# A change to a kernel

A Trainium2 kernel in raw Bass for eight cores. Each change is traced through the code before it is run; then its result is given, and at the end why.

## The inputs

From the reference program:

~~~python
D_MODEL = 1024
BATCH = 1
SEQ = 1024
DEPTH = 1
HEAD_DIM = 64
ATTN_WIDTH = D_MODEL // 2
CONV_WIDTH = D_MODEL - ATTN_WIDTH
N_Q_HEADS = ATTN_WIDTH // HEAD_DIM
N_KV_HEADS = 2
GQA_GROUP = N_Q_HEADS // N_KV_HEADS
KV_WIDTH = N_KV_HEADS * HEAD_DIM
WINDOW = 128
BLOCK = 128
ROT_DIM = HEAD_DIM // 4
ROPE_THETA = 500000.0
CONV_W = 3
D_FF = 2816
N_MOD = 9
LN_EPS = 1e-5
DN_ALPHA = (2.0 * DEPTH) ** 0.25
DN_BETA = (8.0 * DEPTH) ** -0.25
IN_WIDTH = ATTN_WIDTH + 2 * KV_WIDTH + 3 * CONV_WIDTH
kernel_name = "hybrid_swa_sink_shortconv_macaron_deepnorm_adaln"
_drawn_inputs = setup_inputs
def setup_inputs(seed: int = 0) -> dict:
    key = jax.random.key(seed)
    ks = jax.random.split(key, 20)
    nrm = lambda k, shape, s: jax.random.normal(k, shape, jnp.float32) * s
    L, D = DEPTH, D_MODEL
    x = jax.random.normal(ks[0], (BATCH, SEQ, D), jnp.float32)
    c = jax.random.normal(ks[1], (BATCH, D), jnp.float32)
    offsets = jax.random.randint(ks[2], (BATCH, 1), 0, 1024, dtype=jnp.int32)
    positions = offsets + jnp.arange(SEQ, dtype=jnp.int32)[None, :]
    return {
        "x": x,
        "c": c,
        "positions": positions,
        "w_ada": nrm(ks[3], (L, D, N_MOD * D), 0.1 * D ** -0.5),
        "b_ada": nrm(ks[4], (L, N_MOD * D), 0.01),
        "ffn1_w_gate_up": nrm(ks[5], (L, D, 2 * D_FF), D ** -0.5),
        "ffn1_w_down": nrm(ks[6], (L, D_FF, D), DN_BETA * D_FF ** -0.5),
        "ln1_g": 1.0 + nrm(ks[7], (L, D), 0.02),
        "ln1_b": nrm(ks[8], (L, D), 0.02),
        "w_in": nrm(ks[9], (L, D, IN_WIDTH), D ** -0.5),
        "conv_w": nrm(ks[10], (L, CONV_W, CONV_WIDTH), CONV_W ** -0.5),
        "attn_sinks": nrm(ks[11], (L, N_Q_HEADS), 1.0),
        "w_out": nrm(ks[12], (L, D, D), DN_BETA * D ** -0.5),
        "ln2_g": 1.0 + nrm(ks[13], (L, D), 0.02),
        "ln2_b": nrm(ks[14], (L, D), 0.02),
        "ffn2_w_gate_up": nrm(ks[15], (L, D, 2 * D_FF), D ** -0.5),
        "ffn2_w_down": nrm(ks[16], (L, D_FF, D), DN_BETA * D_FF ** -0.5),
        "ln3_g": 1.0 + nrm(ks[17], (L, D), 0.02),
        "ln3_b": nrm(ks[18], (L, D), 0.02),
    }
def setup_inputs(seed=0):
    import zlib
    import numpy as np
    out = dict(_drawn_inputs(seed))
    spreads = {}
    factors = {'b_ada': 5.093,
     'attn_sinks': 8.0,
     'ln2_g': 2.714,
     'ln2_b': 2.839,
     'ln3_g': 2.878,
     'ln3_b': 2.903}
    for name, (base, spread) in spreads.items():
        noise = np.random.default_rng([zlib.crc32(name.encode()), seed]).standard_normal(out[name].shape)
        drawn = base * np.exp(spread * noise) if base else spread * noise
        out[name] = __import__('jax').numpy.asarray(drawn.astype(out[name].dtype))
    for name, factor in factors.items():
        out[name] = (out[name] * factor).astype(out[name].dtype)
    return out
~~~

## The kernel

This version passes the check below. Parts that the changes do not touch are left out, as marked.

~~~python
from contextlib import ExitStack
import numpy as np
import concourse.bass as bass
import concourse.mybir as mybir
from concourse.alu_op_type import AluOpType as ALU
F32 = mybir.dt.float32
F32R = mybir.dt.float32r
I32 = mybir.dt.int32
ACT = mybir.ActivationFunctionType
AXX = mybir.AxisListType.X
CORES = 8
P = 128
D = 1024
SEQ = 1024
KT = D // P
HALF = 512
D_FF = 2816
CHUNK = 256
FC = D_FF // CHUNK
FT = CHUNK // P
HEAD_DIM = 64
N_HEADS = 8
PAIRS = N_HEADS // 2
HEAD_ORDER = [h for j in range(PAIRS) for h in (j, j + PAIRS)]
ATTN_W = 512
CONV_W = 512
KV_W = 128
# ... lines 28 to 30 left out
CH = CONV_W // P
# ... lines 32 to 34 left out
ALPHA = 2.0 ** 0.25
# ... lines 36 to 45 left out
OWN, HALO = 0, 1
TOK = (slice(P, 2 * P), slice(0, P))
PIECE = 1024
GU = 4
PER_CHUNK = GU + FT
MIX0 = PER_CHUNK * FC
Q_P = MIX0
KV_P = Q_P + 4
B_P = KV_P + 2
U_P = (B_P + 4, B_P + 8)
C_P = (B_P + 6, B_P + 10)
OUT_P = B_P + 12
# ... lines 58 to 71 stand in the diff
HALVES_OF = [2, 3, 2, 3, 2, 3, 2, 3, 3, 3, 0]
LOADED_STRIPS = 17
# ... lines 74 to 90 left out
    at, out = FIRST_HALVES, []
# ... lines 92 to 96 left out
HALVES = half_ranges()
# ... lines 98 to 100 left out
G2 = 2 * FC
def release_table():
    out, parts = {}, []
# ... lines 104 to 108 left out
    for c in range(FC):
        n0, before = PER_CHUNK * c, [PER_CHUNK * c - FT] if c else []
        if c + 1 < FC:
            chunk(n0, 2 * c + 1, before)
# ... lines 113 to 119 stand in the diff
    out |= {Q_P + 3: ("q", 1), KV_P + 1: ("kv", 2), C_P[0] + 1: ("uc", 2), B_P + 3: ("b", 1), C_P[1] + 1: ("uc", 4),
            OUT_P + KT - 1: ("out", 1)}
# ... lines 122 to 125 left out
    return out | {n: ("part", i + 1) for i, n in enumerate(parts)}
QUARTERS = 4 * (len(STRIPS) - LOADED_STRIPS)
# ... lines 128 to 134 stand in the diff
            q += 1
    assert q == N_PIECES + QUARTERS
# ... lines 137 to 143 stand in the diff
    return slot_at(PLACE[n])
def raw_before(n):
    return max((i for i in range(PLACE[n]) if slot_at(i) == raw_slot(n)), default=None)
# ... lines 147 to 160 stand in the diff
    with ExitStack() as ctx:
        def sb(name, shape, dt=F32):
            return ctx.enter_context(nc.sbuf_tensor(name, shape, dt))
        def sem(name):
            return ctx.enter_context(nc.semaphore(name))
        raw = sb("raw", [P, RAW_SLOTS, PIECE])
        w_hi = sb("w_hi", [P, SPLIT_SLOTS, PIECE], F32R)
        w_lo = sb("w_lo", [P, SPLIT_SLOTS, PIECE], F32R)
        arena = sb("arena", [P, STRIP_SLOTS * STRIP])
        h_hi = sb("h_hi", [P, KT, 2 * P], F32R)
        h_lo = sb("h_lo", [P, KT, 2 * P], F32R)
        x = [sb("x_own", [P, D]), sb("x_halo", [P, D])]
        gate_row = sb("gate_row", [P, 3, D])
# ... lines 174 to 178 left out
        a_hi = sb("a_hi", [P, 2, FT, P], F32R)
        a_lo = sb("a_lo", [P, 2, FT, P], F32R)
# ... lines 181 to 188 left out
        affine = sb("affine", [P, 3, 2, KT])
# ... lines 190 to 198 left out
        def raw_place(n):
            i = raw_slot(n) - RAW_SLOTS
            return raw[:, i + RAW_SLOTS, :] if i < 0 else arena[:, PIECE * i:PIECE * (i + 1)]
        used = [0]
        def scratch(n):
            used[0] += n
            assert used[0] <= STRIP_SLOTS * STRIP
            return arena[:, used[0] - n:used[0]]
        q_sb = scratch(ATTN_W)
        kv_sb = scratch(2 * 2 * KV_W).rearrange("p (t n) -> p t n", t=2)
# ... lines 209 to 228 stand in the diff
            return (probs, late_probs)[j // 2][:, j % 2]
# ... lines 230 to 235 left out
        def down_banks(g):
            first = 2 if g >= G2 or g % 2 == HALO else 0
            return bank[first:first + 2]
        sum_bank = bank[7]
        q_bank, kv_bank, qT_bank, kT_bank, attn_bank, b_bank, bT_bank = (bank[i] for i in (4, 5, 0, 1, 5, 4, 6))
        out_banks = bank[2:4]
# ... lines 242 to 248 left out
        s_raw = [sem(f"piece_loaded{i}") for i in range(WIDE_SLOTS)]
        s_strip = [sem(f"strip_loaded{i}") for i in range(STRIP_SLOTS)]
        s_hi = sem("piece_hi")
        s_lo_v = sem("piece_lo_by_vector")
        s_lo_p = sem("piece_lo_by_gpsimd")
        s_part = sem("first_piece_of_a_product_used")
# ... lines 255 to 268 left out
        s_table = sem("rope_tables_ready")
# ... lines 270 to 275 stand in the diff
        s_tr = sem("product_transposed")
        s_ahi = sem("act_hi_ready")
        s_alo = sem("act_ready")
        s_down = sem("down_done")
        s_dhalf = sem("first_half_before_ln_done")
        s_norm = sem("halves_normalised")
        s_q = sem("q_done")
        s_kv = sem("kv_done")
        s_qc = sem("q_copied")
# ... lines 285 to 292 left out
        s_p = sem("probs_ready")
# ... lines 294 to 300 stand in the diff
        s_z = sem("z_ready")
        s_b = sem("b_done")
# ... lines 303 to 310 stand in the diff
        s_store = sem("rows_stored")
# ... lines 312 to 317 stand in the diff
            else:
                eng.wait_ge(s_mod, MOD_COUNT[i])
        block = ctx.enter_context(nc.Block())
        @block.sync
        def _(sp):
# ... lines 323 to 333 stand in the diff
                sp.dma_start(raw_place(n), t["weights"][PLACE[n]]).then_inc(s_raw[raw_slot(n)], 16)
            def load_half(m):
                before = m - STRIP_SLOTS
                if before >= 0:
                    sp.wait_ge(s_acc, acc_count(4 * (before + 1)))
                sp.dma_start(strip_slot(m), t["strips"][m].rearrange("p (k n) -> p k n", n=HALF)
                             ).then_inc(s_strip[m % STRIP_SLOTS], 16)
            sp.dma_start(cols[:], t["cols"][:, :]).then_inc(s_cols, 16)
# ... lines 342 to 354 left out
            load_piece(3)
            for n in range(GU, PER_CHUNK):
# ... lines 357 to 368 stand in the diff
                sp.dma_start(out[:, HALF * i:HALF * (i + 1)], x[OWN][:, HALF * i:HALF * (i + 1)]).then_inc(s_done, 16)
            sp.wait_ge(s_done, 32)
        @block.tensor
        def _(pe):
            def three(ps, st_hi, st_lo, mv_hi, mv_lo, first, last):
                pe.matmul(ps, st_hi, mv_hi, start=first, stop=False)
# ... lines 375 to 381 stand in the diff
                             first, last)
            def turn_rows(step):
                stage, tile, half = step
# ... lines 385 to 387 left out
                else:
                    pe.wait_ge(s_norm, {(1, OWN): 0, (1, HALO): 2, (2, OWN): 4}[stage, tile] + half + 1)
# ... lines 390 to 431 left out
            def turn_product(g):
                pe.wait_ge(s_prod, g + 1)
                if g >= 1:
                    pe.wait_ge(s_alo, g)
                for f in range(FT):
                    mm = pe.transpose(prodT_bank(g)[:, f, :], prod[:, g % 2, P * f:P * f + P], ident[:])
                mm.then_inc(s_tr, 1)
# ... lines 439 to 482 left out
            for c in range(1, FC):
# ... lines 484 to 495 left out
                else:
                    down(halo - 2)
# ... lines 498 to 513 stand in the diff
                    mm.then_inc(s_part, 1)
            def kv(tile):
                pe.wait_ge(s_prod, 2 * FC)
                if tile == HALO:
# ... lines 518 to 527 stand in the diff
                        mm.then_inc(s_part, 1)
# ... lines 529 to 577 stand in the diff
                elif j == 2:
                    pe.wait_ge(s_msk, 2)
                for h in range(2):
                    r = slice(HEAD_DIM * h, HEAD_DIM * (h + 1))
                    mm = pe.matmul(score_banks[:, h, 2 * P * (j % 2):2 * P * (j % 2 + 1)], qT[r, j, :], kT[r, :], start=True, stop=True)
                mm.then_inc(s_score, 1)
            def turn_probs(j):
                pe.wait_ge(s_p, j + 1)
                if j >= 2:
                    pe.wait_ge(s_pTc, j - 1)
                for h in range(2):
                    for k in range(2):
                        at = 2 * P * h + P * k
                        mm = pe.transpose(bank[j % 2][:, at:at + P], probs_of(j)[:, h, P * k:P * k + P], ident[:])
                mm.then_inc(s_pT, 1)
            def values(j):
                pe.wait_ge(s_pTc, j + 1)
                for h in range(2):
                    for k, tile in enumerate((HALO, OWN)):
                        v0 = KV_W + HEAD_DIM * h
                        mm = pe.matmul(attn_bank[HEAD_DIM * h:HEAD_DIM * (h + 1), P * j:P * j + P],
                                       kv_sb[:, tile, v0:v0 + HEAD_DIM], probsT[:, j % 2, h, k, :], start=k == 0, stop=k == 1)
                mm.then_inc(s_pv, 1)
            def turn_b():
                pe.wait_ge(s_bc, 1)
                pe.wait_ge(s_z, 3)
                for i in range(CH):
# ... lines 605 to 621 stand in the diff
                b = (bank[7], b_bank)[i % 2] if ln == 1 else (bank[0], bank[1])[i % 2]
# ... lines 623 to 638 stand in the diff
                    if k == 1:
                        pe.wait_ge(s_z, CH)
                    norm_row(k - 1, 1)
            for k in range(split, KT):
                mm = project(k, 0)
            mm.then_inc(s_dhalf, 1)
            for k in range(split, KT):
                project(k, 1).then_inc(s_out if k == KT - 1 else s_part, 1)
# ... lines 647 to 671 left out
            down(g)
        @block.scalar
# ... lines 674 to 684 stand in the diff
                    act.wait_ge(s_prod, g - 1)
                act.activation(sg[:, g % 2, :], gu_bank(g)[:, 0:CHUNK], ACT.Silu).then_inc(s_sg, 1)
            def act_hi(g):
# ... lines 688 to 695 stand in the diff
                e = H_STEPS.index(step)
                act.wait_ge(s_tx, e + 1)
                if stage == 0:
# ... lines 699 to 711 stand in the diff
                stage = strip // 6
                factor = 1.0 if stage == 1 else 0.5
                if i == 4:
                    act.wait_ge(s_h, 4)
                act.activation(gate_row[:, stage, HALF * (strip % 2):HALF * (strip % 2 + 1)], sum_bank[:], ACT.Identity,
                               bias=half_c[:, stage % 2:stage % 2 + 1], scale=factor).then_inc(s_gate, 1)
# ... lines 718 to 758 left out
            first_products(HALVES[0])
            for n in range(PER_CHUNK + GU, 2 * PER_CHUNK):
# ... lines 761 to 767 stand in the diff
                silu(own)
                act_hi(halo - 2)
# ... lines 770 to 774 left out
                if c + 1 < FC:
# ... lines 776 to 781 left out
                    first_products(HALVES[c][2:])
                    hi(n + 4)
# ... lines 784 to 797 stand in the diff
                act.wait_ge(s_kv, tile + 1)
# ... lines 799 to 809 stand in the diff
            def copy_u(i):
# ... lines 811 to 817 stand in the diff
                for h in range(2):
                    act.activation(probs_of(j)[:, h, :], probs_of(j)[:, h, :], ACT.Exp, bias=s[:, 2 + h:3 + h],
                                   accum_out=s[:, 6 + h:7 + h])
                act.activation(s[:, 8:10], s[:, 4:6], ACT.Exp).then_inc(s_exp, 1)
            def copy_probsT(j):
# ... lines 823 to 825 left out
# ... lines 826 to 866 stand in the diff
# ... lines 867 to 879 left out
        def _(dve):
            chain = [0]
            def step(ins, wait=True):
                ins.then_inc(s_chain, 1)
                chain[0] += 1
                if wait:
# ... lines 886 to 893 stand in the diff
                i = m // 2
                dve.wait_ge(s_strip[m % STRIP_SLOTS], 16 * (m // STRIP_SLOTS + 1))
                part, a = strip_slot(m), acc[:, i % 2, :]
# ... lines 897 to 905 left out
            def late_products(q):
                n, i = N_PIECES + q, LOADED_STRIPS + q // 4
                part, a = raw_place(n).rearrange("p (k n) -> p k n", n=HALF), acc[:, i % 2, :]
                dve.wait_ge(s_raw[raw_slot(n)], 16 * raw_count(n))
                for k in range(2):
                    kt = 2 * (q % 4) + k
                    c = cond[:, kt:kt + 1]
                    if kt == 0:
                        dve.tensor_scalar(a, part[:, k, :], c, None, ALU.mult).then_inc(s_acc, 1)
                    else:
                        dve.wait_ge(s_acc, acc_count(8 * i + kt))
                        dve.scalar_tensor_tensor(a, part[:, k, :], c, a, ALU.mult, ALU.add).then_inc(s_acc, 1)
# ... lines 918 to 945 left out
            def h_step(hs):
                stage, tile, half = hs
                e = H_STEPS.index(hs)
                if e in BY_SCALAR:
                    dve.wait_ge(s_mh, BY_SCALAR.index(e) + 1)
                hi, lo_ = (a[:, 4 * half:4 * half + 4, TOK[tile]] for a in (h_hi, h_lo))
                step(dve.tensor_copy(hi, h_tmp(e)))
                dve.tensor_tensor(lo_, h_tmp(e), hi.bitcast(F32), ALU.subtract).then_inc(s_h, 1)
            def modulate(hs):
                stage, tile, half = hs
                e = H_STEPS.index(hs)
                dve.wait_ge(s_tx, e + 1)
# ... lines 958 to 966 stand in the diff
                    dve.wait_ge(s_tr, g - 1)
                dve.tensor_tensor(prod[:, g % 2, :], sg[:, g % 2, :], gu_bank(g)[:, CHUNK:], ALU.mult).then_inc(s_prod, 1)
# ... lines 969 to 983 stand in the diff
# ... lines 984 to 988 left out
                for i in range(NEWTON_STEPS):
# ... lines 990 to 997 stand in the diff
                for i in range(2):
                    at = slice(HALF * i, HALF * (i + 1))
                    dve.tensor_scalar(x[tile][:, at], x[tile][:, at], ln_s[:, li, 20:21], ln_s[:, li, 21:22], ALU.mult, ALU.add
                                      ).then_inc(s_norm, 1)
            def residual(ln, i):
                at = slice(HALF * (i % 2), HALF * (i % 2 + 1))
# ... lines 1004 to 1066 left out
            for m in HALVES[0]:
# ... lines 1068 to 1074 stand in the diff
                    lo(n)
# ... lines 1076 to 1092 left out
            act_lo(own)
# ... lines 1094 to 1107 stand in the diff
                cos, sin = (a[:, tile, :].unsqueeze(1).to_broadcast([P, n, ROT]) for a in (cos_t, sin_t))
# ... lines 1109 to 1112 left out
                dve.tensor_tensor(heads[:, :, 0:ROT], straight, swapped, ALU.add).then_inc(s_rope, 1)
                roped[0] += 1
                dve.wait_ge(s_rope, roped[0])
# ... lines 1116 to 1122 stand in the diff
            dve.wait_ge(s_table, 2)
            dve.wait_ge(s_qc, 1)
# ... lines 1125 to 1139 stand in the diff
                for tap in (1, 2):
                    step(dve.scalar_tensor_tensor(conv[:, i, :], z[:, i, tap:tap + P], w[tap], conv[:, i, :], ALU.mult,
                                                  ALU.add))
            def softmax_max(j):
                s, p = at_s[:, j, :], probs_of(j)
                dve.wait_ge(s_score, j + 2 - j % 2)
# ... lines 1146 to 1152 stand in the diff
                dve.wait_ge(s_msk, j + 1)
# ... lines 1154 to 1157 left out
            def softmax_norm(j):
                s, p = at_s[:, j, :], probs_of(j)
                dve.wait_ge(s_exp, j + 1)
# ... lines 1161 to 1168 stand in the diff
            softmax_norm(0)
            softmax_norm(1)
# ... lines 1171 to 1204 stand in the diff
                if c:
# ... lines 1206 to 1221 left out
            for i in range(2):
                at = slice(HALF * i, HALF * (i + 1))
                step(dve.scalar_tensor_tensor(x[OWN][:, at], x[OWN][:, at], s[:, 12:13], gain[i][:], ALU.subtract, ALU.mult),
                     i == 1)
            for i in range(2):
                at = slice(HALF * i, HALF * (i + 1))
                dve.scalar_tensor_tensor(x[OWN][:, at], x[OWN][:, at], s[:, 20:21], bias[i][:], ALU.mult, ALU.add
                                         ).then_inc(s_store, 1)
# ... lines 1230 to 1237 stand in the diff
    def pieces(w, tiles):
# ... lines 1239 to 1287 left out
        halo = x[first - P:first] if core else np.zeros((P, D), np.float32)
# ... lines 1289 to 1308 left out
~~~

## The check

Each version is built for the chip and then run in the instruction-level simulator with its race detector on. The run must end, and the outputs must be finite and agree with the reference within bounds. A version can fail by a data race, a semaphore race, a deadlock, NaN or inf, wrong values, a read of memory that it has not written, or a refusal by the build. The simulator fills memory that was never written with NaN and refuses most reads of bytes that still belong to an earlier tile. The race detector takes semaphore waits and drains, with what follows from them, as order. Queue order serves between TensorE's matmuls and transposes, except in the row-tile case below; on another engine it does not order a compute instruction's write after an earlier compute instruction's read, whatever the distance. It also counts as data races, when nothing orders them, two engines on one PSUM bank and 32-partition quadrant, reads included; two matmuls from different row tiles of one tiling mode into one bank and quadrant; and two Pool instructions in which different Q7 cores both read or both write the same 16 partitions, the cores being counted from each operand's start partition. A wait on an engine's compute instruction covers its earlier compute instructions. Most reads of SBUF or PSUM bytes last written under another tensor's name are refused, padding included.

## Change 1, to the kernel above

~~~diff
--- before.py
+++ after.py
@@ -58,14 +58,22 @@
 FFN2_0 = OUT_P + KT
 N_PIECES = FFN2_0 + PER_CHUNK * FC
 SPLIT_SLOTS = 12
+AHEAD = 2 * PER_CHUNK
+def is_split(n):
+    return n < MIX0 or n >= FFN2_0
+def split_index(n):
+    assert is_split(n)
+    return n if n < MIX0 else n - (FFN2_0 - MIX0)
+def split_piece(i):
+    return i if i < MIX0 else i + (FFN2_0 - MIX0)
+N_SPLIT = split_index(N_PIECES)
 ON_POOL = (set(range(GU)) | {PER_CHUNK * c + i for c in range(FC) for i in (GU, GU + 1)}
-           | {FFN2_0 + PER_CHUNK * c + GU + 1 for c in range(FC)}
-           | {*range(KV_P, C_P[0]), *range(U_P[1], OUT_P), *range(OUT_P, OUT_P + 3),
-              *range(FFN2_0, FFN2_0 + GU)})
+           | {FFN2_0 + PER_CHUNK * c + GU + 1 for c in range(2, FC)}
+           | {FFN2_0 + i for i in (2, 3, 4, 5, 6, 8, 10)})
 STRIPS = [0, 2, 1, 3, 4, 5, 6, 8, 7, 9, 10, 11, 12, 14, 13, 15, 16, 17]
 STRIP_SLOTS = 3
 STRIP = 2048
-RAW_SLOTS = 7
+RAW_SLOTS = 10
 WIDE_SLOTS = RAW_SLOTS + STRIP_SLOTS * STRIP // PIECE
 FIRST_STRIPS = 4
 FIRST_HALVES = 2 * FIRST_STRIPS
@@ -113,7 +121,7 @@
         else:
             parts.extend(before)
             chunk(n0, 2 * c + 1, [n0 + GU])
-    parts += [*range(Q_P, Q_P + 3), B_P, B_P + 1, KV_P, B_P + 2]
+    parts += [*range(Q_P, Q_P + 3), *range(B_P, B_P + 3), KV_P]
     for i in range(2):
         parts += [U_P[i], U_P[i] + 1, C_P[i]]
     parts += range(OUT_P, OUT_P + KT - 1)
@@ -128,7 +136,9 @@
 QUARTERS_AFTER = {C_P[0] + 1: QUARTERS}
 def stream():
     out, q = [], N_PIECES
-    for n in range(N_PIECES):
+    early = PER_CHUNK
+    for n in [*range(MIX0), *range(FFN2_0, FFN2_0 + early), *range(MIX0, OUT_P), *range(FFN2_0 + early, FFN2_0 + AHEAD),
+              *range(OUT_P, FFN2_0), *range(FFN2_0 + AHEAD, N_PIECES)]:
         out.append(n)
         for _ in range(QUARTERS_AFTER.get(n, 0)):
             out.append(q)
@@ -137,7 +147,7 @@
     return out
 STREAM = stream()
 PLACE = {n: i for i, n in enumerate(STREAM)}
-FIRST_WIDE = PLACE[FFN2_0]
+FIRST_WIDE = PLACE[FFN2_0 + AHEAD]
 def slot_at(i):
     return i % RAW_SLOTS if i < FIRST_WIDE else (RAW_SLOTS + i - FIRST_WIDE) % WIDE_SLOTS
 def raw_slot(n):
@@ -147,14 +157,16 @@
 def raw_count(n):
     return sum(slot_at(i) == raw_slot(n) for i in range(PLACE[n] + 1))
 RELEASED = release_table()
-LO_COUNT = {n: sum((m in ON_POOL) == (n in ON_POOL) for m in range(n + 1)) for n in range(N_PIECES)}
+LO_COUNT = {n: sum(is_split(m) and (m in ON_POOL) == (n in ON_POOL) for m in range(n + 1))
+            for n in range(N_PIECES) if is_split(n)}
 MOD_COUNT = [sum(not is_gate(s) for s in STRIPS[:i + 1]) for i in range(len(STRIPS))]
 GATE_COUNT = [sum(is_gate(s) for s in STRIPS[:i + 1]) for i in range(len(STRIPS))]
 H_STEPS = [(0, OWN, 0), (0, HALO, 0), (0, OWN, 1), (0, HALO, 1), (1, OWN, 0), (1, OWN, 1), (1, HALO, 0), (1, HALO, 1),
            (2, OWN, 0), (2, OWN, 1)]
-BY_SCALAR = [e for e, (stage, _, half) in enumerate(H_STEPS) if stage == 0 or half == 1]
+BY_SCALAR = [e for e, (stage, _, half) in enumerate(H_STEPS) if stage == 0 or (stage == 2 and half == 1)]
+SPLIT_STEPS = [step for step in H_STEPS if step[0] != 1]
 def h_count(*step):
-    return H_STEPS.index(step) + 1
+    return SPLIT_STEPS.index(step) + 1
 def acc_count(k_tiles):
     return k_tiles - min(LOADED_STRIPS, -(-k_tiles // KT))
 def build(nc, t, out):
@@ -209,20 +221,26 @@
         qT = scratch(ATTN_W).rearrange("p (j n) -> p j n", n=P)
         kT = scratch(2 * P)
         probs = scratch(2 * 2 * 2 * P).rearrange("p (s h k) -> p s h k", s=2, h=2)
+        h_own = scratch(KT * (P + 2)).rearrange("p (k n) -> p k n", k=KT)
         probsT = scratch(2 * 2 * 2 * P).rearrange("p (s h k q) -> p s h k q", s=2, h=2, k=2)
         u_sb = scratch(2 * (P + 2)).rearrange("p (s n) -> p s n", s=2)
         z = scratch(CH * (P + 2)).rearrange("p (i n) -> p i n", i=CH)
-        ln_tmp = scratch(D)
-        late_probs = ln_tmp.rearrange("p (s h k) -> p s h k", s=2, h=2)
+        late_probs = x[HALO][:].rearrange("p (s h k) -> p s h k", s=2, h=2)
+        at_sb = x[HALO][:, 0:ATTN_W].rearrange("p (j n) -> p j n", n=P)
+        h_halo = gate_row[:, 0, :].rearrange("p (k n) -> p k n", k=KT)
         conv = sg[:].rearrange("p a (i n) -> p (a i) n", n=P)
         mask = prod[:, 0, :]
         rope_tmp = acc[:, 0, 0:2 * N_HEADS * ROT].rearrange("p (a h r) -> p a h r", a=2, h=N_HEADS)
         b_sb = q_sb
-        at_hi, at_lo = (a[:].rearrange("p a b n -> p (a b) n") for a in (a_hi, a_lo))
-        conv_hi, conv_lo = (a[:, 0:CH, TOK[HALO]] for a in (h_hi, h_lo))
         def h_tmp(e):
-            place = ln_tmp if 4 <= e < 8 else gate_row[:, 0, :]
-            return place[:, HALF * (e % 2):HALF * (e % 2 + 1)].rearrange("p (d n) -> p d n", d=4)
+            return gate_row[:, 0, HALF * (e % 2):HALF * (e % 2 + 1)].rearrange("p (d n) -> p d n", d=4)
+        def h_place(step):
+            stage, tile, half = step
+            if stage != 1:
+                return h_tmp(H_STEPS.index(step))
+            if tile == OWN:
+                return h_own[:, 4 * half:4 * half + 4, 2:P + 2]
+            return h_halo[:, 4 * half:4 * half + 4, :]
         bank_pair = [ctx.enter_context(nc.psum_tensor(f"banks{2 * i}_{2 * i + 1}", [P, 2, HALF], F32)) for i in range(4)]
         bank = [bank_pair[i // 2][:, i % 2, :] for i in range(8)]
         def probs_of(j):
@@ -270,6 +288,9 @@
         s_tx = sem("rows_transposed")
         s_mh = sem("rows_modulated")
         s_h = sem("h_ready")
+        s_hm_v = sem("mixer_h_by_vector")
+        s_hm_a = sem("mixer_h_by_scalar")
+        s_edge = sem("conv_history_placed")
         s_gu = sem("gate_up_done")
         s_sg = sem("silu_done")
         s_prod = sem("product_done")
@@ -294,7 +315,6 @@
         s_pT = sem("probs_transposed")
         s_pTc = sem("probsT_copied")
         s_pv = sem("values_done")
-        s_athi = sem("attn_hi_ready")
         s_at = sem("attn_ready")
         s_uc = sem("uc_done")
         s_u = sem("u_copied")
@@ -303,8 +323,6 @@
         s_bc = sem("b_copied")
         s_bT = sem("b_transposed")
         s_cprod = sem("conv_gated")
-        s_chi = sem("conv_hi_ready")
-        s_conv = sem("conv_ready")
         s_out = sem("out_projected")
         s_row = sem("ln_row_spread")
         s_rowuse = sem("ln_row_used")
@@ -312,6 +330,10 @@
         s_done = sem("output_stored")
         def wait_lo(eng, n):
             eng.wait_ge(s_lo_p if n in ON_POOL else s_lo_v, LO_COUNT[n])
+        def wait_released(eng, n):
+            what, count = RELEASED[n]
+            eng.wait_ge({"part": s_part, "gate_up": s_gu, "down": s_down, "q": s_q, "kv": s_kv, "uc": s_uc, "b": s_b,
+                         "out": s_out}[what], count)
         def wait_summed_read(eng, i):
             if is_gate(STRIPS[i]):
                 eng.wait_ge(s_gate, GATE_COUNT[i])
@@ -323,11 +345,14 @@
             def load_piece(n):
                 if raw_before(n) is not None:
                     before = STREAM[raw_before(n)]
-                    if before < N_PIECES:
+                    if before < N_PIECES and is_split(before):
                         wait_lo(sp, before)
+                    elif before < N_PIECES:
+                        wait_released(sp, before)
                     else:
                         sp.wait_ge(s_acc, acc_count(8 * LOADED_STRIPS + 2 * (before - N_PIECES + 1)))
-                if n == FFN2_0:
+                if n == STREAM[FIRST_WIDE]:
+                    sp.wait_ge(s_uc, CH)
                     sp.wait_ge(s_bT, 1)
                     sp.wait_ge(s_pv, PAIRS)
                     sp.wait_ge(s_cprod, 1)
@@ -357,12 +382,14 @@
                 load_piece(n)
             for c in range(FC):
                 for i in range(PER_CHUNK):
-                    load_piece(PER_CHUNK * (c + 1) + i)
+                    load_piece(STREAM[PER_CHUNK * (c + 1) + i])
                     if i % 2 and i // 2 < len(HALVES[c]):
                         load_half(HALVES[c][i // 2])
+            for n in STREAM[MIX0 + PER_CHUNK:PLACE[B_P]]:
+                load_piece(n)
             sp.wait_ge(s_tr, 2 * FC - 1)
             sp.dma_start(mask, t["mask"][:, :]).then_inc(s_mask, 16)
-            for n in STREAM[MIX0 + PER_CHUNK:]:
+            for n in STREAM[PLACE[B_P]:]:
                 load_piece(n)
             for i in range(2):
                 sp.wait_ge(s_store, i + 1)
@@ -375,7 +402,17 @@
                 pe.matmul(ps, st_hi, mv_lo, start=False, stop=False)
                 return pe.matmul(ps, st_lo, mv_hi, start=False, stop=last)
             def w(n, width):
-                return [a[:, n % SPLIT_SLOTS, :].rearrange("p (k n) -> p k n", n=width) for a in (w_hi, w_lo)]
+                s = split_index(n) % SPLIT_SLOTS
+                return [a[:, s, :].rearrange("p (k n) -> p k n", n=width) for a in (w_hi, w_lo)]
+            def wait_loaded(n):
+                pe.wait_ge(s_raw[raw_slot(n)], 16 * raw_count(n))
+            def mixer_h(tile, k):
+                return h_own[:, k, 2:P + 2] if tile == OWN else h_halo[:, k, :]
+            def wait_mixer_h(tile, half):
+                pe.wait_ge(s_hm_a if half else s_hm_v, tile + 1)
+            def direct(ps, tile, n, width, k, k_in_piece):
+                w_raw = raw_place(n).rearrange("p (k n) -> p k n", n=width)[:, k_in_piece]
+                return pe.matmul(ps, mixer_h(tile, k), w_raw, start=k == 0, stop=k == KT - 1)
             def by_tokens(ps, tile, n, width, k, k_in_piece, first, last):
                 hi, lo = w(n, width)
                 return three(ps, h_hi[:, k, TOK[tile]], h_lo[:, k, TOK[tile]], hi[:, k_in_piece], lo[:, k_in_piece],
@@ -498,16 +535,16 @@
                     turn_product(own)
                     down(own)
                     gate_up(halo, every)
-            turn_product(2 * FC - 1)
             turn_rows((1, OWN, 0))
             turn_rows((1, OWN, 1))
+            turn_product(2 * FC - 1)
             down(2 * FC - 1)
             for k in every:
                 if k % 2 == 0:
-                    wait_lo(pe, Q_P + k // 2)
+                    wait_loaded(Q_P + k // 2)
                 if k % 4 == 0:
-                    pe.wait_ge(s_h, h_count(1, OWN, k // 4))
-                mm = by_tokens(q_bank, OWN, Q_P + k // 2, HALF, k, k % 2, k == 0, k == KT - 1)
+                    wait_mixer_h(OWN, k // 4)
+                mm = direct(q_bank, OWN, Q_P + k // 2, HALF, k, k % 2)
                 if k == KT - 1:
                     mm.then_inc(s_q, 1)
                 elif k % 2:
@@ -518,10 +555,9 @@
                     pe.wait_ge(s_kvc, 1)
                 for k in every:
                     if k % 4 == 0:
-                        wait_lo(pe, KV_P + k // 4)
-                        pe.wait_ge(s_h, h_count(1, tile, k // 4))
-                    mm = by_tokens(kv_bank[:, 2 * KV_W * tile:2 * KV_W * (tile + 1)], tile, KV_P + k // 4, 2 * KV_W, k,
-                                   k % 4, k == 0, k == KT - 1)
+                        wait_loaded(KV_P + k // 4)
+                        wait_mixer_h(tile, k // 4)
+                    mm = direct(kv_bank[:, 2 * KV_W * tile:2 * KV_W * (tile + 1)], tile, KV_P + k // 4, 2 * KV_W, k, k % 4)
                     if k == KT - 1:
                         mm.then_inc(s_kv, 1)
                     elif k % 4 == 3 and tile == HALO:
@@ -529,49 +565,48 @@
             def b_gate(ks):
                 for k in ks:
                     if k % 2 == 0:
-                        wait_lo(pe, B_P + k // 2)
-                    mm = by_tokens(b_bank, OWN, B_P + k // 2, HALF, k, k % 2, k == 0, k == KT - 1)
+                        wait_loaded(B_P + k // 2)
+                    mm = direct(b_bank, OWN, B_P + k // 2, HALF, k, k % 2)
                     if k == KT - 1:
                         mm.then_inc(s_b, 1)
                     elif k % 2:
                         mm.then_inc(s_part, 1)
             kv(OWN)
+            pe.wait_ge(s_qc, 1)
+            b_gate(low)
             turn_rows((1, HALO, 0))
             turn_rows((1, HALO, 1))
+            b_gate(high)
             pe.wait_ge(s_rope, 1)
             for j in range(PAIRS):
                 mm = pe.transpose(qT_bank[:, P * j:P * j + P], q_sb[:, P * j:P * j + P], ident[:])
             mm.then_inc(s_qkT, 1)
-            pe.wait_ge(s_qc, 1)
-            b_gate(low)
-            kv(HALO)
             def turn_k(tile):
                 pe.wait_ge(s_rope, 2 + tile)
                 if tile == HALO:
                     pe.wait_ge(s_qkTc, 2)
                 pe.transpose(kT_bank[:, TOK[tile]], kv_sb[:, tile, 0:KV_W], ident[:]).then_inc(s_qkT, 1)
-            def conv_inputs(i, between=()):
-                if i >= 2:
+            def conv_inputs(i):
+                if i == 0:
+                    pe.wait_ge(s_alo, 2 * FC)
+                    pe.wait_ge(s_edge, 1)
+                elif i == 1:
+                    wait_summed_read(pe, LOADED_STRIPS - 1)
+                else:
                     pe.wait_ge(s_z, i - 1)
-                else:
-                    pe.wait_ge(s_alo, 2 * FC)
-                    wait_summed_read(pe, LOADED_STRIPS - 1)
                 at = slice(P * (i % 2), P * (i % 2) + P)
                 for m, n0 in enumerate((U_P[i // 2], C_P[i // 2])):
                     for k in every:
                         n = n0 + k // 4
-                        hi, lo = w(n, CHUNK)
                         if k % 4 == 0:
-                            wait_lo(pe, n)
-                        mm = three(bank[6 + i % 2][:, 2 * P * m:2 * P * (m + 1)], hi[:, k % 4, at], lo[:, k % 4, at],
-                                   h_hi[:, k, :], h_lo[:, k, :], k == 0, k == KT - 1)
+                            wait_loaded(n)
+                        w_raw = raw_place(n).rearrange("p (k n) -> p k n", n=CHUNK)
+                        mm = pe.matmul(bank[6 + i % 2][:, 2 * P * m:2 * P * m + P + 2], w_raw[:, k % 4, at], h_own[:, k, :],
+                                       start=k == 0, stop=k == KT - 1)
                         if m and k == KT - 1:
                             mm.then_inc(s_uc, 1)
                         elif i % 2 and k % 4 == 3:
                             mm.then_inc(s_part, 1)
-                    if m == 0:
-                        for action, j in between:
-                            action(j)
             def score(j):
                 if j == 0:
                     pe.wait_ge(s_qkTc, 3)
@@ -605,17 +640,25 @@
                     mm = pe.transpose(bT_bank[:, P * i:P * i + P], b_sb[:, P * i:P * i + P], ident[:])
                 mm.then_inc(s_bT, 1)
             turn_k(OWN)
-            b_gate(high)
+            kv(HALO)
+            conv_inputs(0)
             turn_k(HALO)
-            conv_inputs(0, [(score, 0), (score, 1)])
-            conv_inputs(1, [(score, 2), (score, 3)])
-            conv_inputs(2, [(turn_probs, 0), (turn_probs, 1)])
+            score(0)
+            score(1)
+            conv_inputs(1)
+            score(2)
+            score(3)
+            conv_inputs(2)
+            turn_probs(0)
+            turn_probs(1)
+            conv_inputs(3)
             values(0)
             values(1)
             turn_probs(2)
             turn_probs(3)
-            conv_inputs(3, [(values, 2), (values, 3)])
             turn_b()
+            values(2)
+            values(3)
             def norm_row(i, ln):
                 if i >= 2:
                     pe.wait_ge(s_rowuse, 4 * (ln - 1) + i - 1)
@@ -623,16 +666,15 @@
                 spread_row(b, 1 + 2 * ln + i // 2, i % 2).then_inc(s_row, 1)
             pe.wait_ge(s_msk, PAIRS)
             def project(k, i):
-                hi, lo = w(OUT_P + k, D)
-                wait_lo(pe, OUT_P + k)
-                a, b = (at_hi[:, k, :], at_lo[:, k, :]) if k < PAIRS else (conv_hi[:, k - PAIRS, :], conv_lo[:, k - PAIRS, :])
-                at = slice(HALF * i, HALF * (i + 1))
-                return three(out_banks[i], a, b, hi[:, 0, at], lo[:, 0, at], k == 0, k == KT - 1)
+                wait_loaded(OUT_P + k)
+                a = at_sb[:, k, :] if k < PAIRS else conv[:, k - PAIRS, :]
+                return pe.matmul(out_banks[i], a, raw_place(OUT_P + k)[:, HALF * i:HALF * (i + 1)], start=k == 0,
+                                 stop=k == KT - 1)
             pe.wait_ge(s_at, 1)
             split = KT - 3
             for k in range(split):
                 if k == PAIRS:
-                    pe.wait_ge(s_conv, 1)
+                    pe.wait_ge(s_cprod, 1)
                 project(k, 0)
                 project(k, 1).then_inc(s_part, 1)
                 if k:
@@ -674,11 +716,10 @@
         def _(act):
             def hi(n):
                 act.wait_ge(s_raw[raw_slot(n)], 16 * raw_count(n))
-                if n >= SPLIT_SLOTS:
-                    what, count = RELEASED[n - SPLIT_SLOTS]
-                    act.wait_ge({"part": s_part, "gate_up": s_gu, "down": s_down, "q": s_q, "kv": s_kv, "uc": s_uc, "b": s_b,
-                                 "out": s_out}[what], count)
-                act.activation(w_hi[:, n % SPLIT_SLOTS, :], raw_place(n), ACT.Copy).then_inc(s_hi, 1)
+                i = split_index(n)
+                if i >= SPLIT_SLOTS:
+                    wait_released(act, split_piece(i - SPLIT_SLOTS))
+                act.activation(w_hi[:, i % SPLIT_SLOTS, :], raw_place(n), ACT.Copy).then_inc(s_hi, 1)
             def silu(g):
                 act.wait_ge(s_gu, g + 1)
                 if g >= 2:
@@ -688,8 +729,6 @@
                 act.wait_ge(s_tr, g + 1)
                 if g >= 2:
                     act.wait_ge(s_down, g - 1)
-                if g == G2 or g == G2 + 1:
-                    act.wait_ge(s_out, 1)
                 act.activation(a_hi[:, g % 2], prodT_bank(g), ACT.Copy).then_inc(s_ahi, 1)
             def modulate(step):
                 stage, tile, half = step
@@ -699,13 +738,17 @@
                     act.wait_ge(s_mod, 2 * half + 2)
                 else:
                     act.wait_ge(s_aff, stage)
-                if e >= 2:
+                if 2 <= e < 4:
                     act.wait_ge(s_h, e - 1)
+                if stage == 1 and tile == HALO:
+                    act.wait_ge(s_norm, 4)
+                if stage == 2:
+                    act.wait_ge(s_kv, 2)
                 for d in range(4):
                     k = 4 * half + d
-                    ins = act.activation(h_tmp(e)[:, d, :], bank[2 * tile + half][:, P * d:P * d + P], ACT.Identity,
+                    ins = act.activation(h_place(step)[:, d, :], bank[2 * tile + half][:, P * d:P * d + P], ACT.Identity,
                                          bias=affine[:, stage, 1, k:k + 1], scale=affine[:, stage, 0, k:k + 1])
-                ins.then_inc(s_mh, 1)
+                ins.then_inc(s_hm_a if stage == 1 else s_mh, 1)
             def gate_out(i):
                 strip = STRIPS[i]
                 act.wait_ge(s_sum, i + 1)
@@ -761,7 +804,7 @@
                 hi(n)
             for c in range(1, FC):
                 own, halo = 2 * c + OWN, 2 * c + HALO
-                n = PER_CHUNK * (c + 1)
+                n = split_piece(PER_CHUNK * (c + 1))
                 hi(n)
                 hi(n + 1)
                 first_products(HALVES[c][0:1])
@@ -784,14 +827,14 @@
                     hi(n + 5)
                 else:
                     act_hi(own)
-                    for i in range(2, PER_CHUNK):
+                    for i in range(2, GU):
                         hi(n + i)
             last = 2 * FC - 1
             silu(last)
+            for n in range(FFN2_0 + GU, FFN2_0 + PER_CHUNK):
+                hi(n)
+            modulate((1, OWN, 1))
             act_hi(last)
-            modulate((1, OWN, 1))
-            for n in range(B_P, B_P + 4):
-                hi(n)
             act.wait_ge(s_q, 1)
             act.activation(q_sb, q_bank, ACT.Copy).then_inc(s_qc, 1)
             def copy_kv(tile):
@@ -799,11 +842,10 @@
                 act.activation(kv_sb[:, tile], kv_bank[:, 2 * KV_W * tile:2 * KV_W * (tile + 1)], ACT.Copy).then_inc(s_kvc, 1)
             copy_kv(OWN)
             modulate((1, HALO, 1))
+            act.wait_ge(s_b, 1)
             act.wait_ge(s_qkT, 1)
+            act.activation(b_sb, b_bank, ACT.Copy).then_inc(s_bc, 1)
             act.activation(qT, quarters(0), ACT.Copy).then_inc(s_qkTc, 1)
-            for n in range(U_P[0], U_P[1]):
-                hi(n)
-            copy_kv(HALO)
             def copy_kT(tile):
                 act.wait_ge(s_qkT, 2 + tile)
                 act.activation(kT[:, TOK[tile]], kT_bank[:, TOK[tile]], ACT.Copy).then_inc(s_qkTc, 1)
@@ -811,7 +853,7 @@
                 act.wait_ge(s_uc, i + 1)
                 if i >= 2:
                     act.wait_ge(s_z, i - 1)
-                act.activation(u_sb[:, i % 2, :], bank[6 + i % 2][:, P - 2:2 * P], ACT.Copy).then_inc(s_u, 1)
+                act.activation(u_sb[:, i % 2, :], bank[6 + i % 2][:, 0:P + 2], ACT.Copy).then_inc(s_u, 1)
             def exps(j):
                 act.wait_ge(s_max, j + 1)
                 s = at_s[:, j, :]
@@ -826,41 +868,30 @@
                 act.activation(probsT[:, j % 2].rearrange("p h k q -> p (h k q)"), bank[j % 2][:], ACT.Copy
                                ).then_inc(s_pTc, 1)
             copy_kT(OWN)
-            act.wait_ge(s_b, 1)
-            act.activation(b_sb, b_bank, ACT.Copy).then_inc(s_bc, 1)
+            copy_kv(HALO)
+            copy_u(0)
             copy_kT(HALO)
-            hi(U_P[1])
-            hi(U_P[1] + 1)
             exps(0)
             exps(1)
-            copy_u(0)
-            hi(C_P[1])
-            hi(C_P[1] + 1)
             copy_u(1)
+            for n in range(FFN2_0 + PER_CHUNK, FFN2_0 + PER_CHUNK + 2):
+                hi(n)
             exps(2)
-            exps(3)
             copy_probsT(0)
             copy_probsT(1)
+            exps(3)
             copy_u(2)
             copy_probsT(2)
             copy_probsT(3)
-            hi(OUT_P)
-            hi(OUT_P + 1)
+            copy_u(3)
             act.wait_ge(s_pv, PAIRS)
-            act.activation(at_hi, attn_bank.rearrange("p (j n) -> p j n", n=P), ACT.Copy).then_inc(s_athi, 1)
-            copy_u(3)
-            hi(OUT_P + 2)
-            hi(OUT_P + 3)
-            act.wait_ge(s_cprod, 1)
-            act.activation(conv_hi, conv, ACT.Copy).then_inc(s_chi, 1)
-            for n in range(OUT_P + 4, OUT_P + KT):
-                hi(n)
-            for n in range(FFN2_0, FFN2_0 + PER_CHUNK):
+            act.activation(at_sb, attn_bank.rearrange("p (j n) -> p j n", n=P), ACT.Copy).then_inc(s_at, 1)
+            for n in range(FFN2_0 + PER_CHUNK + 2, FFN2_0 + AHEAD):
                 hi(n)
             modulate((2, OWN, 1))
             for c in range(FC):
                 g, n = G2 + c, FFN2_0 + PER_CHUNK * (c + 1)
-                more = c + 1 < FC
+                more = 0 < c and c + 1 < FC
                 if more:
                     hi(n)
                     hi(n + 1)
@@ -886,8 +917,8 @@
                     dve.wait_ge(s_chain, chain[0])
             def lo(n):
                 assert n not in ON_POOL
-                dve.wait_ge(s_hi, n + 1)
-                s = n % SPLIT_SLOTS
+                dve.wait_ge(s_hi, split_index(n) + 1)
+                s = split_index(n) % SPLIT_SLOTS
                 dve.tensor_tensor(w_lo[:, s, :], raw_place(n), w_hi[:, s, :].bitcast(F32), ALU.subtract
                                   ).then_inc(s_lo_v, 1)
             def products(m, between=()):
@@ -958,9 +989,12 @@
                 dve.wait_ge(s_aff, stage)
                 for d in range(4):
                     k = 4 * half + d
-                    step(dve.tensor_scalar(h_tmp(e)[:, d, :], bank[2 * tile + half][:, P * d:P * d + P],
-                                           affine[:, stage, 0, k:k + 1], affine[:, stage, 1, k:k + 1], ALU.mult, ALU.add),
-                         d == 3)
+                    ins = dve.tensor_scalar(h_place(hs)[:, d, :], bank[2 * tile + half][:, P * d:P * d + P],
+                                            affine[:, stage, 0, k:k + 1], affine[:, stage, 1, k:k + 1], ALU.mult, ALU.add)
+                    if stage == 1 and d == 3:
+                        ins.then_inc(s_hm_v, 1)
+                    else:
+                        step(ins, d == 3)
             def product(g):
                 dve.wait_ge(s_sg, g + 1)
                 if g >= 2:
@@ -969,15 +1003,14 @@
             def act_lo(g):
                 dve.wait_ge(s_ahi, g + 1)
                 dve.tensor_tensor(a_lo[:, g % 2], prodT_bank(g), a_hi[:, g % 2].bitcast(F32), ALU.subtract).then_inc(s_alo, 1)
-            def layer_norm(li, stage, tile, banks, whole, count, between=None):
+            def layer_norm(li, stage, tile, banks, whole, count):
                 s = ln_s[:, li, :]
                 at = [slice(HALF * i, HALF * (i + 1)) for i in range(2)]
-                tmp = gate_row[:, 0, :] if stage else ln_tmp
                 dve.wait_ge(s_gate, 2 * stage + 2)
                 for i in range(2):
                     dve.wait_ge(whole if i else s_dhalf, count if i else li + 1)
-                    step(dve.tensor_tensor(tmp[:, at[i]], banks[i][:], gate_row[:, stage, at[i]], ALU.mult))
-                    step(dve.scalar_tensor_tensor(x[tile][:, at[i]], x[tile][:, at[i]], ALPHA, tmp[:, at[i]], ALU.mult,
+                    step(dve.tensor_tensor(banks[i][:], banks[i][:], gate_row[:, stage, at[i]], ALU.mult))
+                    step(dve.scalar_tensor_tensor(x[tile][:, at[i]], x[tile][:, at[i]], ALPHA, banks[i][:], ALU.mult,
                                                   ALU.add))
                     step(dve.bn_stats(s[:, 6 * i:6 * i + 6], x[tile][:, at[i]]), i == 1)
                 step(dve.bn_aggr(s[:, 12:14], s[:, 0:12]))
@@ -990,8 +1023,6 @@
                     r, new = (s[:, 17:18], s[:, 19:20]) if i % 2 == 0 else (s[:, 19:20], s[:, 17:18])
                     step(dve.tensor_scalar(s[:, 18:19], r, r, s[:, 14 + i:15 + i], ALU.mult, ALU.mult))
                     step(dve.tensor_scalar(new, s[:, 18:19], -3.0, r, ALU.add, ALU.mult))
-                    if between and i == 1:
-                        between()
                 step(dve.tensor_scalar(s[:, 20:21], s[:, 19:20], (-0.5) ** NEWTON_STEPS, None, ALU.mult), False)
                 step(dve.tensor_scalar(s[:, 21:22], s[:, 19:20], s[:, 12:13], -(-0.5) ** NEWTON_STEPS, ALU.mult, ALU.mult))
             def normalise(li, tile):
@@ -1068,7 +1099,7 @@
                 products(m)
             for c in range(1, FC):
                 own, halo = 2 * c + OWN, 2 * c + HALO
-                halves, n = HALVES[c], PER_CHUNK * (c + 1)
+                halves, n = HALVES[c], split_piece(PER_CHUNK * (c + 1))
                 if halves:
                     products(halves[0], (n, n + 1))
                 else:
@@ -1094,14 +1125,11 @@
             for stage in (1, 2):
                 dve.wait_ge(s_mod, 4 * (stage + 1))
                 affine_cols(stage, slice(0, KT))
-            lo(Q_P + 2)
-            lo(Q_P + 3)
-            layer_norm(0, 0, OWN, down_banks(own), s_down, own + 1, lambda: product(halo))
+            layer_norm(0, 0, OWN, down_banks(own), s_down, own + 1)
             normalise(0, OWN)
+            product(halo)
+            modulate((1, OWN, 0))
             act_lo(halo)
-            modulate((1, OWN, 0))
-            h_step((1, OWN, 0))
-            h_step((1, OWN, 1))
             roped = [0]
             def rope(heads, tile):
                 n, r = heads.shape[1], ROT // 2
@@ -1116,7 +1144,6 @@
             def rope_k(tile):
                 dve.wait_ge(s_kvc, tile + 1)
                 rope(kv_sb[:, tile, 0:KV_W].rearrange("p (h n) -> p h n", n=HEAD_DIM), tile)
-            dve.wait_ge(s_h, h_count(1, OWN, 1))
             layer_norm(1, 0, HALO, down_banks(halo), s_down, halo + 1)
             normalise(1, HALO)
             dve.wait_ge(s_sum, LOADED_STRIPS)
@@ -1125,15 +1152,14 @@
             rope(q_sb.rearrange("p (h n) -> p h n", n=HEAD_DIM), OWN)
             rope_k(OWN)
             modulate((1, HALO, 0))
-            h_step((1, HALO, 0))
-            h_step((1, HALO, 1))
-            lo(C_P[0])
-            lo(C_P[0] + 1)
+            dve.wait_ge(s_hm_v, 2)
+            dve.wait_ge(s_hm_a, 2)
+            dve.tensor_copy(h_own[:, :, 0:2], h_halo[:, :, P - 2:P]).then_inc(s_edge, 1)
             rope_k(HALO)
             def short_conv(i):
                 w = [cols[:, COL_TAPS + CH * tap + i:COL_TAPS + CH * tap + i + 1] for tap in range(3)]
                 dve.wait_ge(s_u, i + 1)
-                dve.tensor_tensor(z[:, i, :], u_sb[:, i % 2, :], bank[6 + i % 2][:, 3 * P - 2:], ALU.mult).then_inc(s_z, 1)
+                dve.tensor_tensor(z[:, i, :], u_sb[:, i % 2, :], bank[6 + i % 2][:, 2 * P:3 * P + 2], ALU.mult).then_inc(s_z, 1)
                 dve.wait_ge(s_z, i + 1)
                 step(dve.tensor_scalar(z[:, i, 0:2], z[:, i, 0:2], cols[:, COL_PAST:COL_PAST + 1], None, ALU.mult))
                 step(dve.tensor_scalar(conv[:, i, :], z[:, i, 0:P], w[0], None, ALU.mult))
@@ -1146,7 +1172,7 @@
                 if j == 0:
                     dve.wait_ge(s_mask, 16)
                 if j >= 2:
-                    dve.wait_ge(s_h, h_count(1, HALO, 1))
+                    dve.wait_ge(s_tx, H_STEPS.index((1, HALO, 1)) + 1)
                 ps = score_banks[:, :, 2 * P * (j % 2):2 * P * (j % 2 + 1)]
                 dve.scalar_tensor_tensor(p, ps, SCALE, mask.unsqueeze(1).to_broadcast([P, 2, 2 * P]), ALU.mult, ALU.add
                                          ).then_inc(s_msk, 1)
@@ -1161,8 +1187,8 @@
                 step(dve.tensor_tensor(s[:, 10:12], s[:, 6:8], s[:, 8:10], ALU.add))
                 step(dve.reciprocal(s[:, 12:14], s[:, 10:12]))
                 dve.tensor_tensor(p, p, s[:, 12:14].unsqueeze(2).to_broadcast([P, 2, 2 * P]), ALU.mult).then_inc(s_p, 1)
-            for q in range(3):
-                late_products(q)
+            late_products(0)
+            late_products(1)
             softmax_max(0)
             softmax_max(1)
             short_conv(0)
@@ -1171,34 +1197,28 @@
             softmax_max(2)
             softmax_max(3)
             short_conv(1)
+            late_products(2)
+            lo(FFN2_0 + PER_CHUNK + 1)
             softmax_norm(2)
             softmax_norm(3)
+            short_conv(2)
             late_products(3)
-            short_conv(2)
-            dve.wait_ge(s_athi, 1)
-            dve.tensor_tensor(at_lo, attn_bank[:].rearrange("p (j n) -> p j n", n=P), at_hi.bitcast(F32), ALU.subtract
-                              ).then_inc(s_at, 1)
             short_conv(3)
             dve.wait_ge(s_bT, 1)
             dve.tensor_tensor(conv, conv, quarters(6), ALU.mult).then_inc(s_cprod, 1)
-            lo(OUT_P + PAIRS - 1)
-            dve.wait_ge(s_chi, 1)
-            dve.tensor_tensor(conv_lo, conv, conv_hi.bitcast(F32), ALU.subtract).then_inc(s_conv, 1)
-            lo(OUT_P + PAIRS)
             for i in range(4):
                 residual(1, i)
-                if i < 3:
-                    lo(OUT_P + PAIRS + 1 + i)
+                if i < 2:
+                    lo(FFN2_0 + PER_CHUNK + 3 + 2 * i)
             dve.wait_ge(s_rowuse, 4)
             layer_norm(2, 1, OWN, out_banks, s_out, 1)
             normalise(2, OWN)
             modulate((2, OWN, 0))
             h_step((2, OWN, 0))
             h_step((2, OWN, 1))
-            lo(FFN2_0 + 4)
             for c in range(FC):
                 g, n = G2 + c, FFN2_0 + PER_CHUNK * (c + 1)
-                more = c + 1 < FC
+                more = 0 < c and c + 1 < FC
                 if more:
                     lo(n)
                     lo(n + 1)
@@ -1230,8 +1250,8 @@
         @block.gpsimd
         def _(pool):
             for n in sorted(ON_POOL):
-                pool.wait_ge(s_hi, n + 1)
-                s = n % SPLIT_SLOTS
+                pool.wait_ge(s_hi, split_index(n) + 1)
+                s = split_index(n) % SPLIT_SLOTS
                 pool.tensor_tensor(w_lo[:, s, :], raw_place(n), w_hi[:, s, :].bitcast(F32), ALU.subtract
                                    ).then_inc(s_lo_p, 1)
 def weight_pieces(w1, d1, w_in, w_out, w2, d2, w_ada):
~~~

### Trace

1. The hunks in order.
 - Constants: `AHEAD=12`, split indices, a new `ON_POOL`, `RAW_SLOTS` 7 to 10.
 - `release_table`, `stream`, `FIRST_WIDE`, `LO_COUNT`, `BY_SCALAR` and `SPLIT_STEPS` are reordered or recounted.
 - Arena: `h_own` added, `ln_tmp` removed. `late_probs` and `at_sb` move to `x[HALO]`; `h_halo` moves to `gate_row[:, 0]`.
 - Semaphores: `s_hm_v`, `s_hm_a`, `s_edge` added; `s_athi`, `s_chi`, `s_conv` removed.
 - Sync: releases of unsplit pieces, `s_uc` before the wide slots, mask load placed before B.
 - TensorE: mixer products read raw fp32 weights, conv inputs are 130 columns wide, order changed.
 - ScalarE, VectorE, GpSimd: splits of mixer pieces dropped, FFN2 pieces split early, `layer_norm` works in PSUM.

2. Stream places. FFN1 is 0..65, FFN2 pieces 0..5 are 66..71, Q 72..75, KV 76..77, B 78..81, U0 82..83, C0 84..85, quarters 86..89, U1 90..91, C1 92..93, FFN2 6..11 at 94..99, OUT 100..107, and FFN2 piece 12 at 108 = `FIRST_WIDE`. Slots are the place modulo 10. Place 82 waits for Q0 and place 86 for KV_P's part. Place 92 waits for U0, released in `conv_inputs(1)`; place 100 waits for U1, released in `conv_inputs(3)`. Does the parts order match TensorE? It issues Q, B_P..B_P+2 and then KV_P in `kv(HALO)`, which is `[*range(Q_P, Q_P + 3), *range(B_P, B_P + 3), KV_P]`. The counts agree.

3. Can the loads and engines lock? VectorE's `late_products(0)` and `(1)` need places 86 and 87, released by `kv(HALO)`, which waits for mixer h and `s_kvc`. ScalarE's two `hi` before `exps(2)` need places 94 and 95, released by the C0 part and `s_uc` 2 in `conv_inputs(1)`, which has no `s_z` wait. `conv_inputs(2)` needs `s_z` 1, which follows `softmax_max(1)`. `softmax_norm(3)` needs `exps(3)`, behind `copy_probsT(1)`, behind `turn_probs(1)`, behind `conv_inputs(2)`. `turn_b` needs `s_z` 3 from `short_conv(2)`, and `copy_u(2)` precedes that. OUT_P+7 at place 107 waits for the low part of FFN2 piece 9, which follows `residual(1, 0)`; that needs only row 0, spread at k == 1. No cycle appears in the printed lines.

4. Low-part coverage. Pieces 0 and 1 of FFN2 are VectorE's in loop c = 10 (`n=66`), 2..5 are GpSimd's. In chunk 1, pieces 6, 8, 10 are GpSimd's and 7, 9, 11 are VectorE's: `lo(FFN2_0 + PER_CHUNK + 1)` and then `+ 3 + 2 * i` for i = 0, 1. ScalarE issues split indices 66..69, 70, 71, 72, 73, 74..77, in order, so `split_index(n) + 1` is the right count. Both FFN2 loops start at c = 1 with piece 12.

5. Counters. `s_h` receives four stage-0 increments and then two of stage 2, so `h_count(2, OWN, 1)` is 6. `BY_SCALAR` is [0, 1, 2, 3, 9], so e = 9 waits for `s_mh` 5, the fifth increment. Each of `s_hm_v` and `s_hm_a` rises on OWN and then on HALO, matching `tile + 1`.

6. Is `h_own` filled before `conv_inputs(0)` reads 130 columns? Columns 2..129 come from both modulates, awaited by TensorE in the Q loop. Columns 0..1 come from `h_halo[:, :, P - 2:P]` after both counts of 2, closed by `pe.wait_ge(s_edge, 1)`. Output columns 0..129 and 256..385 fit the 512-column bank, and `short_conv` reads `2 * P:3 * P + 2`.

7. Aliases. `h_halo` replaces gate row 0 after `s_norm` 4 on ScalarE; VectorE's half follows `s_tx` 7, past the halo layer norm. `late_probs` waits for `s_tx` 8, so the transposes of `x[HALO]` are done. `at_sb` overwrites them after `s_pv` 4. `conv`, an alias of `sg`, is read by TensorE until `s_out`; `silu(22)` waits for `s_gu` 23, later on TensorE. The wide slots wait for `s_uc` 4, `s_bT`, `s_pv` and `s_cprod`, which covers `h_own`.

8. PSUM. `layer_norm` writes `banks[i][:]` with one PSUM input per instruction, fp32, as the Trainium skill's PSUM page allows VectorE. `turn_rows` reuses banks 0 and 1 after `s_norm` and banks 2 and 3 after counts 3 and 4. B into bank 4 waits for `s_qc`. `turn_product(21)` now follows the OWN rows, and `product(halo)` follows `normalise(0, OWN)`, so that order is consistent.

9. Arena use in floats: 512 + 512 + 512 + 256 + 1024 + 1040 + 1024 + 260 + 520 = 5660, within 6144, so the assert holds.

10. SBUF per partition, in bytes, since `raw` grows by 3 × 4096 = 12288.
 - `raw`: 10 × 1024 × 4 = 40960.
 - `w_hi`, `w_lo`: 2 × 12 × 4096 = 98304, running 139264.
 - `arena`: 6144 × 4 = 24576, running 163840.
 - `h_hi`, `h_lo`: 2 × 8192, running 180224.
 - `x`: 8192, running 188416. `gate_row`: 12288, running 200704.
 - `a_hi`, `a_lo`: 2 × 2048, running 204800.
 - `sg` must hold 2 × 256 floats (`conv` views it as 4 × 128), and `prod` has two slots of 256: 4096, running 208896.
 - `acc` has two rows of `HALF` floats: 4096, running 212992.

11. Is there room? The Trainium skill's SBUF page gives 224 KiB active less 16 KiB descriptor scratch, about 208 KiB, which is 212992 bytes. The sum already equals that, without `ident` (at least 512 bytes for a 128-wide transpose), `affine` (192), `cols`, `cond`, `ln_s`, `at_s` and the rope tables. Could `sg`, `prod` or `acc` be views of something counted? Their declarations are left out. All three are live in FFN1 beside `h_hi`, the split slots, raw slots and strips, so there is little for them to share. The diff removes no `sb(...)`: `ln_tmp` was an arena view. Before the change the same sum was 200704, which fitted. Now it exceeds the limit by at least 704 bytes.

12. The schedule, counts and aliases hold in the printed lines. The tensor allocations pass the usable SBUF, and that is met while the kernel is being built, before any instruction runs. The remaining doubt is the hidden declarations and whether the scratch is reserved in this build. The forecast is a refusal for lack of space.

Verdict before the run: the build refuses it (chance of passing: 27 in 100).

### Result

The version passed the check. It also gave the right result on a Trainium2 chip.

## Why change 1 passed

A near version deadlocked:

~~~text
DeadlockException: Deadlock detected!
simulate(): machine quiescent with 52 timeline(s) still parked — deadlock:
  core 0 I-1672: parked on SemWait { wait: SyncWait { sync_type: semaphore, id: 115, ant_name: Some("piece_loaded9"), wait_mode: sem_ge_imm, wait_value: Some(128), wait_reg: None }, receive_overhead_ns: 29 }
  core 0 I-272: parked on SemWait { wait: SyncWait { sync_type: semaphore, id: 126, ant_name: Some("piece_lo_by_vector"), wait_mode: sem_ge_imm, wait_value: Some(43), wait_reg: None }, receive_overhead_ns: 0 }
[cut]
~~~

From that version to this one:

~~~diff
--- before.py
+++ after.py
@@ -70,5 +70,5 @@
 ON_POOL = (set(range(GU)) | {PER_CHUNK * c + i for c in range(FC) for i in (GU, GU + 1)}
            | {FFN2_0 + PER_CHUNK * c + GU + 1 for c in range(2, FC)}
-           | {FFN2_0 + i for i in range(2, AHEAD, 2)})
+           | {FFN2_0 + i for i in (2, 3, 4, 5, 6, 8, 10)})
 STRIPS = [0, 2, 1, 3, 4, 5, 6, 8, 7, 9, 10, 11, 12, 14, 13, 15, 16, 17]
 STRIP_SLOTS = 3
@@ -1153,9 +1153,7 @@
             rope_k(OWN)
             modulate((1, HALO, 0))
-            lo(FFN2_0 + 3)
             dve.wait_ge(s_hm_v, 2)
             dve.wait_ge(s_hm_a, 2)
             dve.tensor_copy(h_own[:, :, 0:2], h_halo[:, :, P - 2:P]).then_inc(s_edge, 1)
-            lo(FFN2_0 + 5)
             rope_k(HALO)
             def short_conv(i):
~~~

The risk is a cycle over raw slot 9. `FFN2_0 + 3` has place 69 and `B_P + 1` place 79, so the load of `B_P + 1` first waits for that FFN2 piece's low part. TensorE needs the load in `b_gate(low)`, ahead of `turn_rows((1, HALO, 0))`.

In the near version VectorE made this low part, in `lo(FFN2_0 + 3)` after `modulate((1, HALO, 0))`, and that call waits for `s_tx` 7 from the same halo transpose. TensorE, the sync queue and VectorE therefore waited in a ring.

The message fits. `piece_loaded9` at 128 is slot 9's eighth load, place 79. `piece_lo_by_vector` at 43 is 40 FFN1 low parts plus FFN2 pieces 0, 1 and 3. The message names no engine, so assigning I-1672 to TensorE and I-272 to the sync queue is likely, from the counts.

Now `FFN2_0 + i for i in (2, 3, 4, 5, 6, 8, 10)` gives piece 3 to GpSimd. Its wait is `s_hi` 70. ScalarE supplies that in `for i in range(2, GU)`, before any stage-1 halo modulation, so the ring is open. The rule comes from the code: a slot's release must not depend on work queued behind the consumer of its next load.

The trace in hindsight. Step 11 went wrong. It took "about 208 KiB" as the exact limit and concluded "Now it exceeds the limit by at least 704 bytes"; the build accepted the kernel. The additions of step 10 are right. However, the Trainium skill's SBUF page ties the 16 KiB scratch to software-generated DMA descriptors. The active size, 229376 bytes, leaves 16384 above the sum of 212992. Whether the reserve was absent or some tensors share bytes is not shown. Step 12 rests on step 11. Step 4's `n=66` is a slip that changes nothing: 66 is the split index, and `split_piece(66)` makes `n` 92, which is `FFN2_0`.

Step 2 began its reuse check at place 82 and step 3 went on to later slots, so no step visited places 76 to 81, which reuse the slots of FFN2 pieces 0 to 5. Step 4 recorded that pieces 2..5 are GpSimd's but did not ask which load needs them. `load_piece`, `b_gate(low)` and the new `ON_POOL` show that edge and why it makes no ring.

To carry over. When weights are prefetched through a shared ring and their splits are divided among engines, trace each slot's release to its issuing queue, and check that nothing ahead of it there waits for work behind the next load's consumer. Before forecasting a space refusal from a reserve, check that the reserve applies in this build.
